# A change to a kernel

A Trainium2 kernel in Tile for eight cores. Each change is traced through the code before it is run; then its result is given, and at the end why.

## The inputs

From the reference program:

~~~python
D_MODEL = 1024
BATCH = 1
SEQ = 1024
DEPTH = 1
N_MEM = 256
D_MIX = D_MODEL
POOL_WIDTH = D_MIX // 4
POOL_WINDOWS = (2, 4, 8, 16)
POOL_GROUP = POOL_WIDTH // 4
CONV_WIDTH = D_MIX // 4
CONV_KSIZE = 31
NSA_WIDTH = D_MIX - POOL_WIDTH - CONV_WIDTH
HEAD_DIM = 64
N_HEADS = NSA_WIDTH // HEAD_DIM
N_KV = 2
Q_PER_KV = N_HEADS // N_KV
KV_WIDTH = N_KV * HEAD_DIM
CMP_LEN = 32
CMP_STRIDE = 16
CMP_HIDDEN = 256
SEL_BLOCK = 64
N_SELECT = 16
WINDOW = 512
Q_BLOCK = 128
N_BRANCH = 3
N_BUCKETS = 32
MAX_EXACT = 16
MAX_DISTANCE = 128
XA_HEADS = 4
XA_HEAD_DIM = D_MODEL // XA_HEADS
D_FF = 4 * D_MODEL
EPS = 1e-6
NEG_INF = -1e30
FORCE = 1e30
IN_SPLITS = (POOL_WIDTH, 2 * CONV_WIDTH, NSA_WIDTH, 6 * KV_WIDTH, N_HEADS * N_BRANCH)
D_IN = POOL_WIDTH + 2 * CONV_WIDTH + NSA_WIDTH + 6 * KV_WIDTH + N_HEADS * N_BRANCH
kernel_name = 'hybrid_pool_conformer_nsa_decoder'
~~~

The reference program's inputs, by name, type and shape, before any split over the cores:

~~~text
x: bfloat16 [1, 1024, 1024]
mem: bfloat16 [1, 256, 1024]
rel_bias: bfloat16 [32, 8]
mix_pre_g: bfloat16 [1, 1024]
mix_post_g: bfloat16 [1, 1024]
w_in: bfloat16 [1, 1024, 2072]
pool_w: bfloat16 [1, 4, 64, 64]
pool_scale: bfloat16 [1, 256]
conv_w: bfloat16 [1, 31, 256]
conv_b: bfloat16 [1, 256]
conv_ln_g: bfloat16 [1, 256]
conv_ln_b: bfloat16 [1, 256]
conv_pw: bfloat16 [1, 256, 256]
cmp_k_pos: bfloat16 [1, 32, 64]
cmp_k_w1: bfloat16 [1, 2048, 256]
cmp_k_w2: bfloat16 [1, 256, 64]
cmp_v_pos: bfloat16 [1, 32, 64]
cmp_v_w1: bfloat16 [1, 2048, 256]
cmp_v_w2: bfloat16 [1, 256, 64]
w_out: bfloat16 [1, 1024, 1024]
xa_pre_g: bfloat16 [1, 1024]
xa_post_g: bfloat16 [1, 1024]
mem_g: bfloat16 [1, 1024]
xa_wq: bfloat16 [1, 1024, 1024]
xa_wk: bfloat16 [1, 1024, 1024]
xa_wv: bfloat16 [1, 1024, 1024]
xa_wo: bfloat16 [1, 1024, 1024]
mlp_pre_g: bfloat16 [1, 1024]
mlp_post_g: bfloat16 [1, 1024]
mlp_w1: bfloat16 [1, 1024, 4096]
mlp_w2: bfloat16 [1, 4096, 1024]
~~~

## The kernel

This version passes the check below. Parts that the changes do not touch are left out, as marked.

~~~python
import contextlib
import itertools
import math
import numpy as np
import ml_dtypes
from concourse import bass, mybir
BF = mybir.dt.bfloat16
F32 = mybir.dt.float32
ACT = mybir.ActivationFunctionType
ALU = mybir.AluOpType
AX = mybir.AxisListType
NEG = -1e30
EPS = 1e-6
ALL8 = ("core_a", "core_b", "hbm")
def input_shard_spec():
    cols = (None, None, ALL8)
    head = ("core_a", "core_b")
    hcols = (None, None, head)
    return {"x": (None, ALL8, None), "xa_wq": hcols, "xa_wk": hcols, "xa_wv": hcols, "xa_wo": (None, head, None), "mem": (None, "hbm", None),
            "mlp_w1": cols, "mlp_w2": (None, ALL8, None)}
def _bucket(n):
    n = np.maximum(n, 0)
    nf = np.maximum(n, 1).astype(np.float32)
    large = 16 + (np.log(nf / np.float32(16)) / np.float32(math.log(128 / 16)) * np.float32(16)).astype(np.int32)
    return np.where(n < 16, n, np.minimum(large, 31))
def _onehot(dist):
    b = _bucket(dist)
    e = np.zeros((33,) + dist.shape, np.float32)
    for i in range(32):
        e[i] = (b == i)
    e[31] -= 1.0
    ok = dist >= 0
    e[:, ~ok] = 0.0
    e[32] = ~ok
    return e
def kernel(tc, ins, outs):
    nc = tc.nc
    bf16 = ml_dtypes.bfloat16
    P = 128
    GRP = [list(range(8))]
# ... lines 41 to 43 left out
    q = np.arange(128)
    m3 = np.where(q[None, :] > q[:, None], 0.0, NEG).astype(np.float32)
    c128 = np.concatenate([ident, anti, m3, swap], 1).astype(bf16)
    e_near = _onehot(255 - np.arange(384))
    e_cmp = _onehot(q[None, :] - 16 * np.arange(46, 63)[:, None] + 865).reshape(33, -1)
    c33 = np.concatenate([e_near, e_cmp], 1).astype(bf16)
    mtab = np.concatenate([np.full(896, NEG), np.zeros(1024)]).astype(np.float32).astype(bf16)
# ... lines 51 to 53 left out
    rbase = 1.0 / win
    rfirst = 1.0 / np.minimum(t1[None, :], win[:, None])
    rc_tab = np.stack([rfirst] + [np.repeat(rbase[:, None], 128, 1)] * 7)
    rc_tab = rc_tab.reshape(8, 2, 128, 128).transpose(0, 2, 1, 3).reshape(8, 128, 256).astype(np.float32)
    d_c128 = nc.inline_tensor(c128, name="kc128")
# ... lines 59 to 62 left out
    wrow = nc.dram_tensor("wrow", [8, 384], BF)
    g_ = lambda n: ins[n][0]
    x, mem, out = ins["x"][0], ins["mem"][0], outs[0][0]
    mm = nc.tensor.matmul
    tr = nc.tensor.transpose
    V, A, G, S = nc.vector, nc.scalar, nc.gpsimd, nc.sync
    with contextlib.ExitStack() as top:
        keep = top.enter_context(tc.sbuf_pool(name="keep", bufs=1))
        psH = top.enter_context(tc.psum_pool(name="psH", bufs=1))
        psO = top.enter_context(tc.psum_pool(name="psO", bufs=1))
        psGs = contextlib.ExitStack()
        psG = psGs.enter_context(tc.psum_pool(name="psG", bufs=2))
        psF = psGs.enter_context(tc.psum_pool(name="psF", bufs=2))
        G_ = lambda: psG.tile([P, 1024], F32, name="G")
        Hb = psH.tile([P, 1024], BF, name="H")
        turn = [0]
        def H_():
            turn[0] ^= 1
            return Hb[:, 512 * turn[0]:512 * turn[0] + 512]
        O_ = lambda: psO.tile([P, 512], F32, name="O")
        F_ = lambda: psF.tile([P, 512], F32, name="F")
        def FB_():
            return F_()[:].bitcast(BF)
        early = contextlib.ExitStack()
        ep = early.enter_context(tc.sbuf_pool(name="ep", bufs=1, side="right"))
        e2 = early.enter_context(tc.sbuf_pool(name="e2", bufs=2, side="right"))
        e3 = early.enter_context(tc.sbuf_pool(name="e3", bufs=3, side="right"))
        e4 = early.enter_context(tc.sbuf_pool(name="e4", bufs=4, side="right"))
        pws = contextlib.ExitStack()
        pw = pws.enter_context(tc.sbuf_pool(name="pw", bufs=1))
        xo = keep.tile([P, 1024], BF, name="xo")
        S.dma_start(out=xo[:], in_=x)
        gB = pw.tile([P, 1024], BF, name="gB")
        A.dma_start(out=gB[:], in_=ins["mix_pre_g"][0:1, :].broadcast_to([P, 1024]))
        cst = keep.tile([P, 512], BF, name="cst")
        A.dma_start(out=cst[:], in_=d_c128[:, :])
        I, J, M3, SW = (cst[:, 128 * i:128 * i + 128] for i in range(4))
        w_in = g_("w_in").rearrange("(k p) n -> p k n", p=P)
        win_t = pw.tile([P, 8, 2072], BF, name="win_t")
        def load_w(c0, c1, k0=0, k1=8):
            return S.dma_start(out=win_t[:, k0:k1, c0:c1], in_=w_in[:, k0:k1, c0:c1])
        rb = ep.tile([33, 8], BF, name="rb")
        e33 = pw.tile([33, 384 + 17 * 128], BF, name="e33")
        rbs = pw.tile([32, 8], BF, name="rbs")
# ... lines 107 to 110 left out
        vec = pw.tile([64, 128], BF, name="vec")
        vec2 = ep.tile([24, 128], BF, name="vec2")
        cw = g_("conv_w")
        S.dma_start(out=vec[0:62, :], in_=cw.rearrange("t (b c) -> b t c", b=2))
        PSC, G_XA, G_MEM, G_MLP = 62, 64, 72, 80
# ... lines 116 to 124 left out
        wz = keep.tile([P, 128], BF, name="wz")
        V.memset(wz[:], 0.0)
        nhalf = keep.tile([P, 1], F32, name="nhalf")
# ... lines 128 to 130 left out
        warm = ep.tile([P, 1], F32, name="warm")
        A.activation(warm[:], nhalf[:], ACT.Exp)
        def spin(n, pin=False):
            t = F_()
            for i in range(n):
                one = mm(t[:, 0:512].rearrange("p (a b) -> p a b", a=4), lhsT=wz[:, 0:128], rhs=wz[:].unsqueeze(1).broadcast_to([P, 4, 128]), start=True, stop=True)
                if pin and i == 0:
                    tc.keep_in_program_order(one)
        def zero(t2d):
            G.memset(t2d.bitcast(F32), 0.0)
        kvall = ep.tile([P, 15, 512], BF, name="kvall")
        callt = ep.tile([P, 15, 16], BF, name="callt")
        mallA = keep.tile([P, 8, 1024], BF, name="mallA")
        mallB = keep.tile([P, 8, 1024], BF, name="mallB")
        qpad = ep.tile([P, 8, 128], BF, name="qpad")
        hal = ep.tile([P, 9, 256], BF, name="hal")
        zero(hal[:, 0, :])
        kx = [ep.tile([P, 1728], BF, name=f"kx{g}") for g in range(2)]
# ... lines 149 to 153 left out
        biasc = ep.tile([P, 8, 64], BF, name="biasc")
        zero(biasc[:].rearrange("p a b -> p (a b)"))
        def rstd_of(ss, n, pool, name, parts=P):
            r = pool.tile([parts, 1], F32, name=name)
            G.tensor_scalar(r[:], ss, 1.0 / n, EPS, op0=ALU.mult, op1=ALU.add)
            G.tensor_tensor(r[:], r[:], nhalf[0:parts, :], op=ALU.pow)
            return r
        ssx = ep.tile([P, 1], F32, name="ssx")
        A.activation(G_()[:], xo[:], ACT.Square, accum_out=ssx[:])
        rx = rstd_of(ssx[:], 1024, ep, "rx")
        xn = gB
# ... lines 165 to 168 left out
        wsb = ep.tile([8, 384], BF, name="wsb")
        V.tensor_copy(wsb[:], bn[0:8, 0:384])
        S.dma_start(out=wrow[:, :], in_=wsb[:])
        near = ep.tile([P, 8, 256], BF, name="near")
        vecT = keep.tile([P, 88], F32, name="vecT")
        for i in range(2):
            V.tensor_scalar(xn[:, 512 * i:512 * i + 512], xn[:, 512 * i:512 * i + 512], rx[:], None, op0=ALU.mult)
        hT = ep.tile([P, 8, 160], BF, name="hT")
        for i in range(2):
# ... lines 178 to 182 left out
            if i == 0:
                V.tensor_copy(dst, src)
            else:
                A.copy(dst, src)
        c1 = contextlib.ExitStack()
        cc = c1.enter_context(tc.collective(replica_groups=GRP, shared_outs=[kvall[:, 7:15, :], hal[:, 1:9, :], callt[:, 7:15, :], mallA[:], mallB[:]], sems=5))
        def gather(dst, src, i):
            inc = cc.remote_dma_broadcast_einops(dst, src, remote_sem=cc.sems[i], repeat="R p f -> S p R f")
            cc.wait_inc(cc.sems[i], inc, acquire=[dst])
        hls = ep.tile([P, 256], BF, name="hls")
# ... lines 193 to 197 left out
        kvs = ep.tile([P, 512], BF, name="kvs")
        kv, vv_ = F_(), O_()
        for k in range(8):
            for s, c0 in enumerate((1536, 1792)):
# ... lines 202 to 206 left out
        mark = ep.tile([1, 1], F32, name="mark")
        with tc.manual_schedule(engines={mybir.EngineType.Pool}):
            gather(kvall[:, 7:15, :], kvs[:], 0)
            sent = G.memset(mark[:], 0.0)
# ... lines 211 to 213 left out
        bdp = [ep.tile([P, 128], BF, name=f"bdp{b}") for b in range(2)]
        for b in range(2):
            zero(bdp[b][:])
        onesr = ep.tile([1, 128], BF, name="onesr")
        G.memset(onesr[:], 2.0)
        def behind(one, other):
            tc.add_manual_dep(one.ins, other.ins.name, mybir.DependencyInfo(mybir.DependencyClass.NoSync, mybir.DependencyReason.DATA), reason="engine order")
            return one
        def after(dma, other):
            tc.add_manual_dep(dma.ins, other.ins.name, mybir.DependencyInfo(mybir.DependencyClass.Sync, mybir.DependencyReason.DATA), reason="queue order")
            return dma
# ... lines 225 to 228 left out
        posr = ep.tile([32, 128], BF, name="posr")
        wbuf = ep.tile([P, 8192], BF, name="wbuf")
        cw1 = [wbuf[:, 4096 * i:4096 * i + 4096].rearrange("p (c n) -> p c n", n=256) for i in range(2)]
        cw2 = [ep.tile([P, 2, 64], BF, name=f"cw2{i}") for i in range(2)]
        for i, n in enumerate(("k", "v")):
            S.dma_start(out=posr[16 * i:16 * i + 16, :], in_=g_(f"cmp_{n}_pos").rearrange("(a b) d -> a (b d)", b=2))
        for i, n in enumerate(("k", "v")):
            after(S.dma_start(out=cw1[i], in_=g_(f"cmp_{n}_w1").rearrange("(c p) n -> p c n", p=P)), sent)
            after(S.dma_start(out=cw2[i][:], in_=g_(f"cmp_{n}_w2").rearrange("(c p) n -> p c n", p=P)), sent)
        after(load_w(0, 768, 0, 4), sent)
        after(load_w(0, 768, 4, 8), sent)
        for i, n in enumerate(["xa_pre_g", "mem_g", "mlp_pre_g"]):
            after(S.dma_start(out=vec2[8 * i:8 * i + 8, :], in_=g_(n).rearrange("(a b) -> a b", b=128)), sent)
        rc = ep.tile([P, 2, 128], F32, name="rc")
        after(S.dma_start(out=rc[:].rearrange("p a b -> p (a b)"), in_=d_rc[bass.ds(pid, 1), :, :].rearrange("a p b -> p (a b)")), sent)
        pw_ = g_("pool_w")
        for b in range(2):
            after(S.dma_start(out=bdp[b][0:64, 0:64], in_=pw_[2 * b]), sent)
            after(S.dma_start(out=bdp[b][64:128, 64:128], in_=pw_[2 * b + 1]), sent)
        cb = ep.tile([1, 256], BF, name="cb")
        after(S.dma_start(out=cb[:], in_=ins["conv_b"][:, :]), sent)
        diag = ep.tile([P, 2, 31, 128], BF, name="diag")
        def tap(eng, i):
            b, t = divmod(i, 31)
            if eng is A:
                A.activation(diag[:, b, t, :], I, ACT.Copy, scale=vecT[:, i:i + 1])
            else:
                eng.tensor_scalar(diag[:, b, t, :], I, vecT[:, i:i + 1], None, op0=ALU.mult)
        oq = G_()
        for j in range(4):
            for k in range(8):
                for g in range(2):
                    c0 = 768 + 256 * g + 64 * j
                    mm(oq[64 * g:64 * g + 64, 128 * j:128 * j + 128], lhsT=win_t[:, k, c0:c0 + 64], rhs=hT[:, k, 32:160], start=(k == 0), stop=(k == 7))
        for k in range(8):
            mm(oq[:, 512:536], lhsT=hT[:, k, 32:160], rhs=win_t[:, k, 2048:2072], start=(k == 0), stop=(k == 7))
        bw = F_()
        for j in range(17):
            mm(bw[:, 8 * j:8 * j + 8], lhsT=e33[:, 384 + 128 * j:512 + 128 * j], rhs=rb[:, :], start=True, stop=True)
        V.tensor_copy(biasc[:, :, 47:64], bw[:, 0:136].rearrange("p (j h) -> p h j", h=8))
        A.mul(qpad[0:64, 0:4, :].rearrange("p a b -> p (a b)"), oq[0:64, 0:512], 0.125)
        V.tensor_scalar(qpad[64:128, 4:8, :].rearrange("p a b -> p (a b)"), oq[64:128, 0:512], 0.125, None, op0=ALU.mult)
        gate = ep.tile([P, 3, 8], F32, name="gate")
        A.activation(gate[:], oq[:, 512:536].rearrange("p (h b) -> p b h", b=3), ACT.Tanh, scale=0.5)
        V.tensor_scalar(gate[:], gate[:], 0.5, 0.5, op0=ALU.mult, op1=ALU.add)
        mixT = keep.tile([P, 8, 128], BF, name="mixT")
        hc = ep.tile([P, 2, 160], BF, name="hc")
        cs = ep.tile([P, 16], BF, name="cs")
        blk = ep.tile([P, 2, 16, 16], BF, name="blk")
        us = [ep.tile([P, 160], F32, name=f"u{b}") for b in range(2)]
        def compress_keys():
            okc, okw = F_(), F_()
            for i in range(2):
                for k in range(8):
                    mm(okc[:, 160 * i:160 * i + 160], lhsT=win_t[:, k, 1280 + 128 * i:1408 + 128 * i], rhs=hT[:, k, :], start=(k == 0), stop=(k == 7))
                if i == 0:
                    yield
            okc3 = okc[:, 0:320].rearrange("p (i t) -> p i t", i=2)
            kcT = ep.tile([P, 2, 160], BF, name="kcT")
            kp = ep.tile([P, 2, 2, 160], BF, name="kp")
            A.copy(kcT[:], okc3)
            behind(V.tensor_copy(kp[0:64, :, 0, :], okc3[0:64]), kw0)
            V.tensor_copy(kp[64:128, :, 1, 0:159], okc3[64:128, :, 1:160])
            yield
            mm(okw[:, 0:320], lhsT=SW, rhs=kcT[:].rearrange("p i t -> p (i t)"), start=True, stop=True)
            okw3 = okw[:, 0:320].rearrange("p (i t) -> p i t", i=2)
            A.copy(kp[0:64, :, 1, :], okw3[0:64])
            V.tensor_copy(kp[64:128, :, 0, 0:159], okw3[64:128, :, 1:160])
            yield
            tp = FB_()
            tr(tp[:, 0:32], posr[:, :], I[0:32, 0:32])
            posT = ep.tile([P, 32], BF, name="posT")
            behind(V.tensor_copy(posT[:], tp[:, 0:32]), kw0)
            for i in range(2):
                for c8 in range(2):
                    o_ = 16 + 16 * c8
                    for g in range(2):
                        src = kp[:, i, g, o_:o_ + 128].rearrange("p (b c h) -> p c b h", c=8, h=2)[:, :, :, 0]
                        V.tensor_tensor(blk[:, i, 8 * c8:8 * c8 + 8, 8 * g:8 * g + 8], src,
                                        posT[:, 16 * i + 8 * c8:16 * i + 8 * c8 + 8].unsqueeze(2).broadcast_to([P, 8, 8]), op=ALU.add)
            yield
        def projections():
            pu = F_()
            for b in range(2):
                for k in range(8):
                    mm(pu[:, 160 * b:160 * b + 160], lhsT=win_t[:, k, 128 * b:128 * b + 128], rhs=hT[:, k, :], start=(k == 0), stop=(k == 7))
                A.copy(us[b][:], pu[:, 160 * b:160 * b + 160])
                yield
            for b in range(2):
                pa = F_()
                for hf, c0 in enumerate((256 + 128 * b, 512 + 128 * b)):
                    for k in range(8):
                        mm(pa[:, 160 * hf:160 * hf + 160], lhsT=win_t[:, k, c0:c0 + 128], rhs=hT[:, k, :], start=(k == 0), stop=(k == 7))
                    if hf == 0:
                        yield
                tg = e2.tile([P, 160], F32, name="tg")
                A.activation(tg[:], pa[:, 160:320], ACT.Tanh, scale=0.5)
                V.scalar_tensor_tensor(hc[:, b, :], tg[:], 1.0, pa[:, 0:160], op0=ALU.add, op1=ALU.mult)
                yield
        def compress():
            oh = F_()
            for i in range(2):
                for hh in range(2):
                    c0 = 32 * i + 16 * hh
                    for c in range(16):
                        mm(oh[:, c0:c0 + 16], lhsT=cw1[i][:, c, 128 * hh:128 * hh + 128], rhs=blk[:, i, c, :], start=(c == 0), stop=(c == 15))
                    yield
            z = ep.tile([P, 64], F32, name="z")
            z2 = ep.tile([P, 64], F32, name="z2")
            V.tensor_copy(z[:], oh[:, 0:64])
            V.tensor_tensor(z2[:], z[:], z[:], op=ALU.mult)
            V.tensor_scalar(z2[:], z2[:], 0.044715, 1.0, op0=ALU.mult, op1=ALU.add)
            V.tensor_tensor(z2[:], z2[:], z[:], op=ALU.mult)
            A.activation(z2[:], z2[:], ACT.Tanh, scale=math.sqrt(2 / math.pi))
            yield
            hid = ep.tile([P, 64], BF, name="hid")
            V.scalar_tensor_tensor(hid[:], z2[:], 1.0, z[:], op0=ALU.add, op1=ALU.mult)
            yield
            o = F_()
            for i in range(2):
                for g in range(2):
                    for hh in range(2):
                        c0 = 32 * i + 16 * hh + 8 * g
                        mm(o[64 * g:64 * g + 64, 8 * i:8 * i + 8], lhsT=cw2[i][:, hh, :], rhs=hid[:, c0:c0 + 8], start=(hh == 0), stop=(hh == 1))
            A.mul(cs[:], o[:, 0:16], 0.5)
            gather(callt[:, 7:15, :], cs[:], 1)
            yield
        def pool_mix():
            dfs = []
            for b in range(2):
                s = [us[b]]
                for i in range(2 + 2 * b):
                    d = 1 << i
                    n = ep.tile([P, 160], F32, name=f"s{i}")
                    lo = (2 << i) - 1
                    V.tensor_tensor(n[:, lo:160], s[-1][:, lo:160], s[-1][:, lo - d:160 - d], op=ALU.add)
                    s.append(n)
                mean = e2.tile([P, 128], F32, name="mean")
                V.tensor_tensor(mean[0:64, :], s[-2][0:64, 32:160], rc[0:64, b, :], op=ALU.mult)
                V.tensor_tensor(mean[64:128, :], s[-1][64:128, 32:160], rc[64:128, b, :], op=ALU.mult)
                df = e2.tile([P, 128], BF, name="df")
                V.tensor_tensor(df[:], mean[:], us[b][:, 32:160], op=ALU.subtract)
                dfs.append(df)
                yield
            op_ = F_()
            for b in range(2):
                mm(op_[:, 128 * b:128 * b + 128], lhsT=bdp[b][:], rhs=dfs[b][:], start=True, stop=True)
                A.activation(mixT[:, b, :], op_[:, 128 * b:128 * b + 128], ACT.Copy, scale=vecT[:, PSC + b:PSC + b + 1])
            yield
        def conv_mix():
            for i in range(62):
                tap((V, A, V)[i % 3], i)
            yield
            ocv = F_()
            for b in range(2):
                for t in range(31):
                    mm(ocv[:, 128 * b:128 * b + 128], lhsT=hc[:, b, 2 + t:130 + t], rhs=diag[:, b, t, :], start=(t == 0), stop=False)
                    if t % 8 == 7:
                        yield
                mm(ocv[:, 128 * b:128 * b + 128], lhsT=onesr[:], rhs=cb[:, 128 * b:128 * b + 128], start=False, stop=True)
            st = ep.tile([P, 6], F32, name="st")
            mv = ep.tile([P, 2], F32, name="mv")
            V.bn_stats(st[:], ocv[:, 0:256])
            V.bn_aggr(mv[:], st[:])
            rl = ep.tile([P, 1], F32, name="rl")
            G.tensor_scalar(rl[:], mv[:, 1:2], 4.0 * EPS, None, op0=ALU.add)
            G.tensor_tensor(rl[:], rl[:], nhalf[:], op=ALU.pow)
            yield
            cv = e2.tile([P, 256], F32, name="cv")
            V.tensor_scalar(cv[:], ocv[:, 0:256], mv[:, 0:1], rl[:], op0=ALU.subtract, op1=ALU.mult)
            V.tensor_tensor(cv[:], cv[:], lng[:], op=ALU.mult)
            V.tensor_tensor(cv[:], cv[:], lnb[:], op=ALU.add)
            th2 = e2.tile([P, 256], F32, name="cv")
            A.activation(th2[:], cv[:], ACT.Tanh, scale=0.5)
            yield
            sl = ep.tile([P, 256], BF, name="sl")
            V.scalar_tensor_tensor(sl[:], th2[:], 1.0, cv[:], op0=ALU.add, op1=ALU.mult)
            yield
            tsl = FB_()
            for b in range(2):
                tr(tsl[:, 128 * b:128 * b + 128], sl[:, 128 * b:128 * b + 128], I)
            slT = ep.tile([P, 256], BF, name="slT")
            V.tensor_copy(slT[:], tsl[:, 0:256])
            yield
            opw = F_()
            for b in range(2):
                for k in range(2):
                    mm(opw[:, 128 * b:128 * b + 128], lhsT=pwt[:, k, 128 * b:128 * b + 128], rhs=slT[:, 128 * k:128 * k + 128], start=(k == 0), stop=(k == 1))
            A.mul(mixT[:, 2:4, :].rearrange("p a b -> p (a b)"), opw[:, 0:256], 0.5)
            yield
        mT = ep.tile([P, 8, 128], BF, name="mT")
        kvT = ep.tile([P, 2, 2, 128], BF, name="kvT")
        wqT = ep.tile([P, 2, 1024], BF, name="wqT")
        msA = mT
        msB = wqT[:, 0]
        memt = ep.tile([P, 1024], BF, name="memt")
        wkv = wbuf[:, 0:6144].rearrange("p (w k n) -> p w k n", w=3, k=8)
        woh = wbuf[:, 6144:8192].rearrange("p (k n) -> p k n", k=2)
        lng = ep.tile([P, 256], BF, name="lng")
        lnb = ep.tile([P, 256], BF, name="lnb")
        after(S.dma_start(out=lng[:], in_=ins["conv_ln_g"][0:1, :].broadcast_to([P, 256])), sent)
        after(S.dma_start(out=lnb[:], in_=ins["conv_ln_b"][0:1, :].broadcast_to([P, 256])), sent)
        pwt = ep.tile([P, 2, 256], BF, name="pwt")
        after(S.dma_start(out=pwt[:], in_=g_("conv_pw").rearrange("(k p) n -> p k n", p=P)), sent)
        after(S.dma_start(out=memt[:], in_=mem), sent)
        def memkv():
            for i, n in enumerate(("xa_wk", "xa_wv", "xa_wq")):
                S.dma_start(out=wkv[:, i], in_=g_(n).rearrange("(k p) n -> p k n", p=P))
            S.dma_start(out=woh, in_=g_("xa_wo").rearrange("(k p) n -> p k n", p=P))
            vt = FB_()
            tr(vt[:, 0:24], vec2[:, :], I[0:24, 0:24])
            V.tensor_copy(vecT[:, 64:88], vt[:, 0:24])
            ssm = e2.tile([P, 1], F32, name="ssm")
            A.activation(wqT[:, 0], memt[:], ACT.Square, accum_out=ssm[:])
            rm = rstd_of(ssm[:], 1024, e2, "rm")
            yield
            V.tensor_scalar(memt[:], memt[:], rm[:], None, op0=ALU.mult)
            for i in range(2):
                for hf in range(2):
                    t = FB_()
                    for k in range(4):
                        tr(t[:, 128 * k:128 * k + 128], wkv[:, 2, 4 * hf + k, 128 * i:128 * i + 128], I)
                    (A.copy if hf else V.tensor_copy)(wqT[:, i, 512 * hf:512 * hf + 512], t[:, 0:512])
                    yield
            for hf in range(2):
                t = FB_()
                for k in range(4):
                    kk = 4 * hf + k
                    tr(t[:, 128 * k:128 * k + 128], memt[:, 128 * kk:128 * kk + 128], I)
                V.tensor_tensor(mT[:, 4 * hf:4 * hf + 4, :], t[:, 0:512].rearrange("p (k t) -> p k t", k=4),
                                vecT[:, G_MEM + 4 * hf:G_MEM + 4 * hf + 4].unsqueeze(2).broadcast_to([P, 4, 128]), op=ALU.mult)
                yield
            for w in range(2):
                om = F_()
                for i in range(2):
                    for k in range(8):
                        mm(om[:, 128 * i:128 * i + 128], lhsT=wkv[:, w, k, 128 * i:128 * i + 128], rhs=mT[:, k, :], start=(k == 0), stop=(k == 7))
                A.copy(kvT[:, w].rearrange("p i t -> p (i t)"), om[:, 0:256])
                yield
            for hf in range(2):
                om = F_()
                for k in range(4):
                    kk = 4 * hf + k
                    for i in range(2):
                        mm(om[:, 128 * k:128 * k + 128], lhsT=wqT[:, i, 128 * kk:128 * kk + 128], rhs=kvT[:, 0, i, :], start=(i == 0), stop=(i == 1))
                V.tensor_tensor(msA[:, 4 * hf:4 * hf + 4, :], om[:].rearrange("p (k t) -> p k t", k=4),
                                vecT[:, G_XA + 4 * hf:G_XA + 4 * hf + 4].unsqueeze(2).broadcast_to([P, 4, 128]), op=ALU.mult)
                if hf == 0:
                    yield
            gather(mallA[:], msA[:].rearrange("p k t -> p (k t)"), 2)
            yield
            for n in range(2):
                om = F_()
                for i in range(2):
                    mm(om[:], lhsT=kvT[:, 1, i, :], rhs=woh[:, i, 512 * n:512 * n + 512], start=(i == 0), stop=(i == 1))
                (V.tensor_copy if n else A.copy)(msB[:, 512 * n:512 * n + 512], om[:])
                if n == 0:
                    yield
            gather(mallB[:], msB, 3)
            yield
        def wload(pool, ap):
            t = pool.tile([P, 4096], BF, name="w")
            v = t[:].rearrange("p (k n) -> p k n", k=ap.shape[1])
            S.dma_start(out=v, in_=ap)
            return v
        def wload2(n, pool):
            v = g_(n).rearrange("(k p) n -> p k n", p=P)
            return [wload(pool, v[:, 4 * i:4 * i + 4, :]) for i in range(2)]
        gpost = []
        def load_post(n):
            t = keep.tile([P, 1024], BF, name=n)
            after(S.dma_start(out=t[:], in_=ins[n][0:1, :].broadcast_to([P, 1024])), sent)
            gpost.append(t)
        load_post("mix_post_g")
        def drain(g):
            for _ in g:
                pass
        V.tensor_copy(hT[:, :, 0:32], hal[:, bass.ds(pidv, 1), :].rearrange("p a (k t) -> p (a k) t", t=32))
        vs = ep.tile([P, 8, 128], BF, name="vs")
        vw = ep.tile([P, 5, 128], BF, name="vw")
        def rel(eng, idx, dst, p0, p1, c0, first, n):
            return (eng.copy if eng is A else eng.tensor_copy)(dst, kvall[p0:p1, bass.ds(idx + first, n), c0:c0 + 128])
        for g, eng, idx in ((0, V, pidv), (1, G, pidg)):
            r = slice(64 * g, 64 * g + 64)
            rel(eng, idx, kf[g][r, :].rearrange("p (a b) -> p a b", b=128), 64 * g, 64 * g + 64, 0, 0, 8)
            last = rel(eng, idx, kw[g][r, :].rearrange("p (a b) -> p a b", b=128), 64 * g, 64 * g + 64, 128, 3, 5)
            if g == 0:
                kw0 = last
                rel(A, pida, vs[:], 0, 128, 256, 0, 8)
                rel(A, pida, vw[:], 0, 128, 384, 3, 5)
        spin(18, pin=True)
        drain(compress_keys())
        negm = ep.tile([P, 3, 8], F32, name="negm")
        sums = ep.tile([P, 3, 8], F32, name="sums")
        rcp = ep.tile([P, 3, 8], F32, name="rcp")
        onat = ep.tile([P, 512], BF, name="onat")
        O = O_()
        ocs = ep.tile([P, 512], F32, name="ocs")
        class Unit:
            def __init__(self, h, br):
                self.h, self.br = h, br
                self.lo, self.hi = (0, 1024) if br == 0 else (128, 768)
                self.n = (self.hi - self.lo) // 128
            def score(self):
                h, g = self.h, self.h // 4
                s = self.s = G_()
                for _ in range(self.spins):
                    mm(s[:, 0:512].rearrange("p (a b) -> p a b", a=4), lhsT=wz[:, 0:128], rhs=wz[:].unsqueeze(1).broadcast_to([P, 4, 128]), start=True, stop=True)
                if self.br == 0:
                    mm(s[:, 0:512], lhsT=qpad[:, h, :], rhs=kf[g][:, 0:512], start=True, stop=True)
                    mm(s[:, 512:1024], lhsT=qpad[:, h, :], rhs=kf[g][:, 512:1024], start=True, stop=False)
                    self.scored = mm(s[:, 768:1024], lhsT=J, rhs=near[:, h, :], start=False, stop=True)
                else:
                    mm(s[:, 128:512], lhsT=qpad[:, h, :], rhs=kw[g][:, 0:384], start=True, stop=False)
                    mm(s[:, 128:256], lhsT=I, rhs=M3, start=False, stop=True)
                    mm(s[:, 512:768], lhsT=qpad[:, h, :], rhs=kw[g][:, 384:640], start=True, stop=False)
                    self.scored = mm(s[:, 512:768], lhsT=J, rhs=near[:, h, :], start=False, stop=True)
            def rowmax(self):
                self.maxed = V.tensor_reduce(negm[:, 1 + self.br, self.h:self.h + 1], self.s[:, self.lo:self.hi], axis=AX.X, op=ALU.max, negate=True)
            def exp(self):
                b, h = 1 + self.br, self.h
                self.p = e4.tile([P, 1024], BF, name="p")
                A.activation(self.p[:, 0:128 * self.n], self.s[:, self.lo:self.hi], ACT.Exp, bias=negm[:, b, h:h + 1], accum_out=sums[:, b, h:h + 1])
            def recip(self):
                b, h = 1 + self.br, self.h
                one = V.reciprocal(rcp[:, b, h:h + 1], sums[:, b, h:h + 1])
                if self.next:
                    behind(one, self.next.maxed)
            def scale(self):
                b, h = 1 + self.br, self.h
                p = self.p[:, 0:128 * self.n]
                G.tensor_scalar(p, p, rcp[:, b, h:h + 1], gate[:, b, h:h + 1], op0=ALU.mult, op1=ALU.mult)
            def transposes(self):
                self.pt = e3.tile([P, 1024], BF, name="pt")
                ahead = self.next.next.next if self.next and self.next.next else None
                for r in range(self.n):
                    one = tr(Hb[:, 128 * r:128 * r + 128], self.p[:, 128 * r:128 * r + 128], I)
                    if ahead and r == 0:
                        behind(one, ahead.scored)
                c = 512 if self.br == 0 else 256
                V.tensor_copy(self.pt[:, 0:c], Hb[:, 0:c])
                A.copy(self.pt[:, c:128 * self.n], Hb[:, c:128 * self.n])
            def pv(self):
                if self.br == 0:
                    return
                h, g = self.h, self.h // 4
                for u, vv in ((self.full, vs), (self, vw)):
                    for r in range(u.n):
                        mm(O[:, 64 * h:64 * h + 64], lhsT=u.pt[:, 128 * r:128 * r + 128], rhs=vv[:, r, 64 * g:64 * g + 64],
                           start=(u.br == 0 and r == 0), stop=(u.br == 1 and r == u.n - 1))
        class CmpUnit:
            def score(self):
                for g in range(2):
                    V.tensor_copy(kc[g][64 * g:64 * g + 64, :].rearrange("p (a b) -> p a b", b=8), callt[64 * g:64 * g + 64, bass.ds(pidv, 8), 0:8])
                vcr = ep.tile([P, 64], BF, name="vcr")
                V.tensor_copy(vcr[:].rearrange("p (a b) -> p a b", b=8), callt[:, bass.ds(pidv, 8), 8:16])
                t = H_()
                self.vc = ep.tile([P, 128], BF, name="vc")
                for hf in range(2):
                    tr(t[64 * hf:64 * hf + 64, 0:128], vcr[:], I)
                V.tensor_copy(self.vc[:], t[:, 0:128])
                s = self.s = F_()
                for h in range(8):
                    mm(s[:, 64 * h:64 * h + 64], lhsT=qpad[:, h, :], rhs=kc[h // 4][:, :], start=(h == 0), stop=False)
                mm(s[:, 0:512], lhsT=I, rhs=biasc[:].rearrange("p h j -> p (h j)"), start=False, stop=True)
            def rowmax(self):
                s3 = self.s[:, 0:512].rearrange("p (h j) -> p h j", j=64)
                m = ep.tile([P, 8], F32, name="mc")
                V.tensor_reduce(m[:], s3, axis=AX.X, op=ALU.max)
                V.tensor_scalar(m[:], m[:], -1e20, None, op0=ALU.max)
                self.sc = ep.tile([P, 8, 64], F32, name="sc")
                V.tensor_tensor(self.sc[:], s3, m[:].unsqueeze(2).broadcast_to([P, 8, 64]), op=ALU.subtract)
            def exp(self):
                self.p = ep.tile([P, 8, 64], BF, name="pc")
                A.activation(self.p[:], self.sc[:], ACT.Exp)
            def recip(self):
                V.tensor_reduce(sums[:, 0, :], self.p[:], axis=AX.X, op=ALU.add)
                V.tensor_scalar(sums[:, 0, :], sums[:, 0, :], 1e-30, None, op0=ALU.max)
                V.reciprocal(rcp[:, 0, :], sums[:, 0, :])
            def scale(self):
                G.tensor_tensor(rcp[:, 0, :], rcp[:, 0, :], gate[:, 0, :], op=ALU.mult)
                G.tensor_tensor(self.p[:], self.p[:], rcp[:, 0, :].unsqueeze(2).broadcast_to([P, 8, 64]), op=ALU.mult)
            def transposes(self):
                t = H_()
                p2 = self.p[:].rearrange("p h j -> p (h j)")
                for i in range(4):
                    tr(t[:, 128 * i:128 * i + 128], p2[:, 128 * i:128 * i + 128], I)
                self.pt = ep.tile([P, 512], BF, name="pct")
                V.tensor_copy(self.pt[:], t[:])
            def pv(self):
                o = [F_(), F_()]
                for h in range(8):
                    r = slice(64 * (h % 2), 64 * (h % 2) + 64)
                    c0 = 64 * (h // 2)
                    mm(o[h % 2][:, c0:c0 + 64], lhsT=self.pt[r, 128 * (h // 2):128 * (h // 2) + 128], rhs=self.vc[r, 64 * (h // 4):64 * (h // 4) + 64], start=True, stop=True)
                for hf in range(2):
                    A.copy(ocs[:].rearrange("p (a b d) -> p b a d", b=2, d=64)[:, hf], o[hf][:, 0:256].rearrange("p (a d) -> p a d", d=64))
        def half_out(g):
            V.tensor_tensor(onat[:, 256 * g:256 * g + 256], O[:, 256 * g:256 * g + 256], ocs[:, 256 * g:256 * g + 256], op=ALU.add)
            tt = H_()
            for i in range(2):
                tr(tt[:, 128 * i:128 * i + 128], onat[:, 256 * g + 128 * i:256 * g + 128 * i + 128], I)
            V.tensor_copy(mixT[:, 4 + 2 * g:6 + 2 * g, :].rearrange("p a b -> p (a b)"), tt[:, 0:256])
        units = [Unit(h, br) for h in range(8) for br in range(2)]
        for f, w in zip(units[0::2], units[1::2]):
            w.full = f
        for i, u in enumerate(units):
            u.next = units[i + 1] if i + 1 < len(units) else None
            u.spins = 3 if i < 3 else 2 if i > 11 else 0
        units.append(CmpUnit())
        NU = len(units)
        def alternate(*gens):
            live = list(gens)
            while live:
                for g in list(live):
                    try:
                        yield next(g)
                    except StopIteration:
                        live.remove(g)
        filler = itertools.chain(compress(), projections(), alternate(itertools.chain(pool_mix(), conv_mix()), memkv()))
        steps = [0, 0, 0, 1, 1, 2, 1, 1, 1, 1, 2] + [3] * 20
        with tc.manual_schedule(engines={mybir.EngineType.PE}):
            for i in range(NU + 5):
                at = lambda d: units[i - d] if 0 <= i - d < NU else None
                if at(0):
                    at(0).score()
                if at(3):
                    at(3).recip()
                    at(3).scale()
                if at(1):
                    at(1).rowmax()
                if at(2):
                    at(2).exp()
                if at(4):
                    at(4).transposes()
                if at(5):
                    at(5).pv()
                for _ in range(steps[i]):
                    next(filler, None)
            drain(filler)
        pws.close()
        wp = top.enter_context(tc.sbuf_pool(name="wp", bufs=2, reuse_waits="tile"))
        wout = wload2("w_out", wp)
        load_post("xa_post_g")
        half_out(0)
        half_out(1)
        c1.close()
        early.close()
        lp = top.enter_context(tc.sbuf_pool(name="lp", bufs=1, side="right", reuse_waits="tile"))
        lp2 = top.enter_context(tc.sbuf_pool(name="lp2", bufs=2, side="right", reuse_waits="tile"))
        load_post("mlp_post_g")
        w1s = wload(lp, g_("mlp_w1").rearrange("(k p) n -> p k n", p=P))
        w2t = lp.tile([P, 4096], BF, name="w2")
        w2s = w2t[:].rearrange("p (k n) -> p k n", k=4)
        S.dma_start(out=w2s, in_=g_("mlp_w2").rearrange("(k p) n -> p k n", p=P))
        psGs.close()
        psM = top.enter_context(tc.psum_pool(name="psM", bufs=6, reuse_waits="tile"))
        M_ = lambda: psM.tile([P, 512], F32, name="M")
        MB_ = lambda: M_()[:].bitcast(BF)
        def spin(n, lhsT, rhs):
            t = M_()
            for _ in range(n):
                mm(t[:], lhsT=lhsT, rhs=rhs, start=True, stop=True)
        def postnorm(s, g, res, name):
            jk = lp2.tile([P, 1024], BF, name="jk")
            ss = lp.tile([P, 2], F32, name="ss" + name)
            yg = lp2.tile([P, 1024], F32, name="yg")
            for i in range(2):
                c = slice(512 * i, 512 * i + 512)
                A.activation(jk[:, c], s[i][:], ACT.Square, scale=1.0 / 32, accum_out=ss[:, i:i + 1])
                V.tensor_tensor(yg[:, c], s[i][:], g[:, c], op=ALU.mult)
            r = lp.tile([P, 1], F32, name="r" + name)
            G.tensor_scalar(r[:], ss[:, 0:1], ss[:, 1:2], EPS, op0=ALU.add, op1=ALU.add)
            G.tensor_tensor(r[:], r[:], nhalf[:], op=ALU.pow)
            xb = lp.tile([P, 1024], BF, name="xb" + name)
# ... lines 704 to 707 left out
        def prestd(xf, name):
            jk = lp2.tile([P, 1024], BF, name="jk")
            ss = lp.tile([P, 1], F32, name="pss" + name)
            A.activation(jk[:], xf[:], ACT.Square, accum_out=ss[:])
            return rstd_of(ss[:], 1024, lp, "pr" + name)
        def transposes(xb, dst_of):
            for hf in range(2):
                t = MB_()
                for k in range(4):
                    kk = 4 * hf + k
                    tr(t[:, 128 * k:128 * k + 128], xb[:, 128 * kk:128 * kk + 128], I)
                for i, cp in enumerate((V.tensor_copy, A.copy)):
                    kk = 4 * hf + 2 * i
                    dst, view = dst_of(kk)
                    cp(dst, view(t[:, 256 * i:256 * i + 256]))
# ... lines 723 to 730 left out
        xT = lp.tile([P, 8, 128], BF, name="xT")
        transposes(xb, lambda k: (xT[:, k:k + 2, :].rearrange("p k t -> p (k t)"), lambda a: a))
        xs = [M_(), M_()]
        def xa_score(n, k):
            mm(xs[n][:].rearrange("p (r t) -> p r t", r=4), lhsT=xT[:, k, :], rhs=mallA[:, 4 * n:4 * n + 4, 128 * k:128 * k + 128], start=(k == 0), stop=(k == 7))
# ... lines 736 to 742 left out
        x1 = lp.tile([P, 1024], F32, name="x1")
        V.scalar_tensor_tensor(x1[:], yg[:], r[:], xo[:], op0=ALU.mult, op1=ALU.add)
        rq = prestd(x1, "a")
        nrq = lp.tile([P, 1], F32, name="nrq")
        G.tensor_scalar(nrq[:], rq[:], -1.0 / 16, None, op0=ALU.mult)
        G.tensor_scalar(rq[:], rq[:], 1.0 / 16, None, op0=ALU.mult)
        mx = lp.tile([P, 4], F32, name="mx")
        sx = lp.tile([P, 4], F32, name="sx")
        px = lp.tile([P, 1024], BF, name="px")
        pxT = lp.tile([P, 1024], BF, name="pxT")
        y = []
        def xa_soft(h):
            s = xs[h // 2][:, 256 * (h % 2):256 * (h % 2) + 256]
            c = slice(256 * h, 256 * h + 256)
            V.tensor_reduce(mx[:, h:h + 1], s, axis=AX.X, op=ALU.max)
            V.tensor_tensor(mx[:, h:h + 1], mx[:, h:h + 1], nrq[:], op=ALU.mult)
            A.activation(px[:, c], s, ACT.Exp, bias=mx[:, h:h + 1], scale=rq[:], accum_out=sx[:, h:h + 1])
        def xa_norm(h):
            c = slice(256 * h, 256 * h + 256)
            V.reciprocal(sx[:, h:h + 1], sx[:, h:h + 1])
            V.tensor_scalar(px[:, c], px[:, c], sx[:, h:h + 1], None, op0=ALU.mult)
            t = MB_()
            for i in range(2):
                tr(t[:, 128 * i:128 * i + 128], px[:, 256 * h + 128 * i:256 * h + 128 * i + 128], I)
            V.tensor_copy(pxT[:, c], t[:, 0:256])
        def xa_out(h):
            if h == 0:
                y.extend([O_(), M_()])
            for k in (2 * h, 2 * h + 1):
                for n in range(2):
                    mm(y[n][:], lhsT=pxT[:, 128 * k:128 * k + 128], rhs=mallB[:, k, 512 * n:512 * n + 512], start=(k == 0), stop=(k == 7))
# ... lines 774 to 781 left out
        for k in range(8):
            (V, G)[k % 2].tensor_scalar(w1s[:, k, :], w1s[:, k, :], vecT[:, G_MLP + k:G_MLP + k + 1], None, op0=ALU.mult)
        NQ = 4
        TC = P // NQ
        xT2 = lp.tile([P, NQ, 8, TC], BF, name="xT2")
        transposes(xb, lambda k: (xT2[:, :, k:k + 2, :], lambda a: a.rearrange("p (k q t) -> p q k t", k=2, q=NQ)))
        spin(10, pxT[:, 896:1024], mallB[:, 7, 0:512])
        xall = [lp.tile([P, 8, 8, TC], BF, name=f"xall{q}") for q in range(NQ)]
        yin = [lp.tile([P, 8, 8, TC], BF, name=f"yin{q}") for q in range(NQ)]
        oallt = lp.tile([P, 8, 1024], BF, name="oallt")
        xo3 = lp.tile([P, 1024], BF, name="xo3")
        gp2 = gpost[2]
        x2 = lp.tile([P, 1024], F32, name="x2")
        def mlp(cc):
# ... lines 796 to 799 left out
            def hidden(q):
                h = lp2.tile([P, 4, 8 * TC], BF, name="hid")
                for i in range(2):
                    s = M_()
                    for j in range(2):
                        for k in range(8):
                            c0 = 256 * i + 128 * j
                            mm(s[:, 256 * j:256 * j + 256], lhsT=w1s[:, k, c0:c0 + 128], rhs=xall[q][:, :, k, :], start=(k == 0), stop=(k == 7))
                    rr = lp2.tile([P, 512], F32, name="rr")
                    A.activation(rr[:], s[:], ACT.Relu)
                    V.tensor_tensor(h[:, 2 * i:2 * i + 2, :].rearrange("p a b -> p (a b)"), rr[:], rr[:], op=ALU.mult)
                return h
            def partial(q, h):
                ys = lp2.tile([P, 8, 8, TC], BF, name="ys")
                for c2 in range(4):
# ... lines 815 to 821 left out
                    if c2 % 2:
                        A.copy(dst, src)
                    else:
                        V.tensor_copy(dst, src)
                inc = cc.remote_dma_broadcast_einops(yin[q][:].rearrange("p r c t -> p r (c t)"), ys[:].rearrange("p r c t -> p r (c t)"),
                                                     remote_sem=cc.sems[NQ + q], rearrange="R p S f -> S p R f")
                cc.wait_inc(cc.sems[NQ + q], inc, acquire=[yin[q][:]])
            def reduce(q, t):
                rows = slice(TC * q, TC * q + TC)
                o = M_()
                for r_ in range(8):
                    mm(o[:, 0:256], lhsT=I, rhs=yin[q][:, r_].rearrange("p c t -> p (c t)"), start=(r_ == 0), stop=(r_ == 7))
                yr = lp2.tile([P, 256], BF, name="yr")
                V.tensor_copy(yr[:], o[:, 0:256])
                for ct in range(8):
                    c0 = 128 * (ct % 4)
                    tr(t[ct // 4][rows, c0:c0 + 128], yr[:, TC * ct:TC * ct + TC], I)
            def finish(q0, q1, t, i):
                rows = slice(TC * q0, TC * q1)
                jk = lp2.tile([P, 1024], BF, name="jk")
                ss = lp2.tile([P, 2], F32, name="ssq")
                yg = lp2.tile([P, 1024], F32, name="yg")
                for hf in range(2):
                    for eng, h in ((A, hf), (V, 1 - hf)):
                        cs_ = slice(512 * h, 512 * h + 512)
                        src = t[h][rows, 0:512]
                        if eng is A:
                            A.activation(jk[rows, cs_], src, ACT.Square, scale=1.0 / 32, accum_out=ss[rows, h:h + 1])
                        else:
                            V.tensor_tensor(yg[rows, cs_], src, gp2[rows, cs_], op=ALU.mult)
                r = lp2.tile([P, 1], F32, name="rfin")
# ... lines 853 to 860 left out
            jk = lp2.tile([P, 1024], BF, name="jk")
            ms2 = lp.tile([P, 1], F32, name="ms2")
            A.activation(jk[:], x2[:], ACT.Square, scale=1.0 / 32, accum_out=ms2[:])
            er4 = lp.tile([P, 1], F32, name="er4")
            G.tensor_scalar(ms2[:], ms2[:], EPS, None, op0=ALU.add)
            G.tensor_tensor(er4[:], ms2[:], ms2[:], op=ALU.mult)
            G.tensor_scalar(er4[:], er4[:], EPS, None, op0=ALU.mult)
            h1 = hidden(1)
            partial(0, h0)
# ... lines 870 to 884 left out
            finish(3, 4, tC, 2)
        with tc.collective(replica_groups=GRP, shared_outs=[t_[:] for t_ in xall + yin] + [oallt[:]], sems=2 * NQ + 3) as cc2:
            mlp(cc2)
~~~

## The check

Each version is built for the chip and then run in the instruction-level simulator with its race detector on. The run must end, and the outputs must be finite and agree with the reference within bounds. A version can fail by a data race, a semaphore race, a deadlock, NaN or inf, wrong values, a read of memory that it has not written, or a refusal by the build. The simulator fills memory that was never written with NaN and refuses most reads of bytes that still belong to an earlier tile. Tile gives a tile its slot at its first write; tiles of one tag take their slots in the order in which the code first writes them, while other ready work may be reordered; a deadlock over slots is found when the kernel is built.

## Change 1, to the kernel above

~~~diff
--- before.py
+++ after.py
@@ -254,6 +254,8 @@
                 A.activation(diag[:, b, t, :], I, ACT.Copy, scale=vecT[:, i:i + 1])
             else:
                 eng.tensor_scalar(diag[:, b, t, :], I, vecT[:, i:i + 1], None, op0=ALU.mult)
+        for i in range(62):
+            tap((V, A, V)[i % 3], i)
         oq = G_()
         for j in range(4):
             for k in range(8):
@@ -287,7 +289,7 @@
             kcT = ep.tile([P, 2, 160], BF, name="kcT")
             kp = ep.tile([P, 2, 2, 160], BF, name="kp")
             A.copy(kcT[:], okc3)
-            behind(V.tensor_copy(kp[0:64, :, 0, :], okc3[0:64]), kw0)
+            V.tensor_copy(kp[0:64, :, 0, :], okc3[0:64])
             V.tensor_copy(kp[64:128, :, 1, 0:159], okc3[64:128, :, 1:160])
             yield
             mm(okw[:, 0:320], lhsT=SW, rhs=kcT[:].rearrange("p i t -> p (i t)"), start=True, stop=True)
@@ -298,7 +300,7 @@
             tp = FB_()
             tr(tp[:, 0:32], posr[:, :], I[0:32, 0:32])
             posT = ep.tile([P, 32], BF, name="posT")
-            behind(V.tensor_copy(posT[:], tp[:, 0:32]), kw0)
+            V.tensor_copy(posT[:], tp[:, 0:32])
             for i in range(2):
                 for c8 in range(2):
                     o_ = 16 + 16 * c8
@@ -376,9 +378,6 @@
                 A.activation(mixT[:, b, :], op_[:, 128 * b:128 * b + 128], ACT.Copy, scale=vecT[:, PSC + b:PSC + b + 1])
             yield
         def conv_mix():
-            for i in range(62):
-                tap((V, A, V)[i % 3], i)
-            yield
             ocv = F_()
             for b in range(2):
                 for t in range(31):
@@ -503,6 +502,8 @@
         def drain(g):
             for _ in g:
                 pass
+        region = contextlib.ExitStack()
+        region.enter_context(tc.manual_schedule(engines={mybir.EngineType.PE, mybir.EngineType.DVE}))
         V.tensor_copy(hT[:, :, 0:32], hal[:, bass.ds(pidv, 1), :].rearrange("p a (k t) -> p (a k) t", t=32))
         vs = ep.tile([P, 8, 128], BF, name="vs")
         vw = ep.tile([P, 5, 128], BF, name="vw")
@@ -517,7 +518,9 @@
                 rel(A, pida, vs[:], 0, 128, 256, 0, 8)
                 rel(A, pida, vw[:], 0, 128, 384, 3, 5)
         spin(18, pin=True)
-        drain(compress_keys())
+        ck = compress_keys()
+        next(ck)
+        next(ck)
         negm = ep.tile([P, 3, 8], F32, name="negm")
         sums = ep.tile([P, 3, 8], F32, name="sums")
         rcp = ep.tile([P, 3, 8], F32, name="rcp")
@@ -645,27 +648,27 @@
                         yield next(g)
                     except StopIteration:
                         live.remove(g)
-        filler = itertools.chain(compress(), projections(), alternate(itertools.chain(pool_mix(), conv_mix()), memkv()))
-        steps = [0, 0, 0, 1, 1, 2, 1, 1, 1, 1, 2] + [3] * 20
-        with tc.manual_schedule(engines={mybir.EngineType.PE}):
-            for i in range(NU + 5):
-                at = lambda d: units[i - d] if 0 <= i - d < NU else None
-                if at(0):
-                    at(0).score()
-                if at(3):
-                    at(3).recip()
-                    at(3).scale()
-                if at(1):
-                    at(1).rowmax()
-                if at(2):
-                    at(2).exp()
-                if at(4):
-                    at(4).transposes()
-                if at(5):
-                    at(5).pv()
-                for _ in range(steps[i]):
-                    next(filler, None)
-            drain(filler)
+        filler = itertools.chain(ck, compress(), projections(), alternate(itertools.chain(pool_mix(), conv_mix()), memkv()))
+        steps = [0, 1, 1, 1, 1, 2, 1, 1, 1, 1, 2] + [3] * 20
+        for i in range(NU + 5):
+            at = lambda d: units[i - d] if 0 <= i - d < NU else None
+            if at(0):
+                at(0).score()
+            if at(3):
+                at(3).recip()
+                at(3).scale()
+            if at(1):
+                at(1).rowmax()
+            if at(2):
+                at(2).exp()
+            if at(4):
+                at(4).transposes()
+            if at(5):
+                at(5).pv()
+            for _ in range(steps[i]):
+                next(filler, None)
+        drain(filler)
+        region.close()
         pws.close()
         wp = top.enter_context(tc.sbuf_pool(name="wp", bufs=2, reuse_waits="tile"))
         wout = wload2("w_out", wp)
~~~

### Trace

1. The hunks, in order.
 - After `tap`: 62 taps are issued before `oq`. They write `diag`, read `I` and `vecT[:, i:i+1]`, and run on V and A.
 - In `compress_keys`: two `behind(..., kw0)` edges are dropped, on `kp[0:64, :, 0, :]` and `posT`.
 - In `conv_mix`: the tap loop and its `yield` are removed, so the generator has one step fewer.
 - Before the `hT[:, :, 0:32]` copy: `region` opens `tc.manual_schedule` over PE and DVE.
 - `drain(compress_keys())` becomes two `next(ck)` calls.
 - The filler chain starts with `ck`, `steps` changes at indices 1 and 2, the PE-only region goes, and `region.close()` follows `drain(filler)`.
 - Shared resources: `psF` with `bufs=2` and tag "F", `psG` with `bufs=2`, `Hb`, `O`.

2. Early taps. Does `vecT[:, 0:62]` have data by then? The visible write, `V.tensor_copy(vecT[:, 64:88], ...)`, covers only columns 64 to 87. The write of the low columns is in left-out lines. No left-out line lies between `tap` and the old use in `conv_mix`, so that write already precedes the new place. `diag` is declared just above `tap`, and its operands are SBUF, legal for V and A. `conv_mix` reads `diag` afterwards, so Tile orders the reads. This closes.

3. Dropped edges. `behind` adds a NoSync edge, used for engine order only. The data dependencies on `okc` and on `tp` remain tracked, and the DVE region now puts the `kw` copy first in any case. No data order is lost.

4. Edges that remain inside the region. `recip` of unit i-3 is placed behind `self.next.maxed`, that is, unit i-2, whose `rowmax` ran at trip i-1. `transposes` of unit i-4 is placed behind `ahead.scored` of unit i-1, scored one trip earlier. Both targets precede their users in code order, so neither edge contradicts program order.

5. `ck` steps. `compress_keys` has four yields: after the first projection, after `kp`, after `okw`, after `blk`. Two are taken before the loop, and trips 1 and 2 take the other two. At trip 3 `ck` ends and `compress()` starts, which reads `blk` after its writes. `okc` and `okw` occupy two F slots; `tp` takes the slot of `okc`, whose readers are earlier in code. No stall forms here.

6. Filler position by trip, counted from trip 3: the running totals are 1, 2, 4, 5, 6, 7, 8, 10 at trips 3 to 10, then 13, 16, 19, 22, 25, 28 at trips 11 to 16. `compress` has 7 yields and `projections` has 6, so total 13 ends both at trip 11. The alternating part has steps a1 to a3 at trip 12, a4 to a6 at 13, a7 to a9 at 14, a10 to a12 at 15, a13 to a15 at 16, and a16 to a18 at 17. Odd steps belong to the pool and convolution chain, even ones to `memkv`.

7. Convolution chain. `pool_mix` gives three yields: a1, a3, a5. `conv_mix` now starts at a7 (trip 14) with `ocv = F_()` and its first eight taps. Yields come at t = 7, 15, 23 for each b, that is a7, a9, a11, a13, a15, a17. At a19 the statistics are issued. At a21 (trip 18) `V.tensor_scalar(cv[:], ocv[:, 0:256], ...)` is the last read of `ocv`. So `ocv` holds one F slot from trip 14 to trip 18.

8. `memkv` steps. m1 is a2; m2 to m5 are the four `wqT` blocks (a4, a6, a8, a10); m6 and m7 are the two `mT` blocks (a12, a14). So m7 falls in trip 16. It does `t = FB_()`, four transposes, then `V.tensor_tensor(mT[:, 4 * hf:4 * hf + 4, :], t[:, 0:512]...`.

9. Compression unit. `units` has 17 entries and `CmpUnit` is index 16. Its `score` runs at trip 16, before the filler: `s = self.s = F_()` and nine matmuls. The readers of `s` are in `rowmax`: `V.tensor_reduce(m[:], s3, ...)` and `V.tensor_tensor(self.sc[:], s3, ...)`. `rowmax` is `at(1)`, so it is issued at trip 17, after the trip-16 filler.

10. Are there enough F slots at trip 16? The pool has two. Slot one holds `ocv` (until trip 18), slot two holds `s` (until trip 17). m7 needs a third tile at its first transpose, so that transpose must wait for a release. `ocv` cannot be released first, because its remaining matmuls (a15, a17, a19) come later on PE, which the region keeps in code order. Only the release of `s` could serve.

11. Can `s` be released? Its last reader is the DVE `tensor_tensor` of trip 17. With DVE in the manual region, DVE follows code order too, and m7's `V.tensor_tensor` into `mT` stands before that reader. That instruction reads `t`, which the blocked transposes must write. PE waits on the slot of `s`, the slot waits on DVE's `rowmax`, and DVE waits on m7's multiply, which waits on PE. The cycle is closed.

12. Does the old code show the same demand without a cycle? There `ocv` began at a9, still trip 14, and m7 was also a14, so three tiles were wanted as well. But only PE was held to code order; DVE could take the ready `rowmax` ahead of m7's multiply and free `s`. The count agrees with the passing version, and the new DVE order is what removes the escape.

13. Remaining places. `psG` keeps two score tiles: unit i is scored at trip i, after unit i-2's `exp` at trip i minus nothing earlier than the same trip. That `exp` is on A, which is not in the region, and its `rowmax` on V was issued at trip i-1, so it closes. `half_out` is outside the region. The pinned `spin` now lies inside a manual region, and its effect on the builder cannot be read from the printed lines.

14. Weighing. No unwritten read or unordered access was found. The cycle in step 11 does not depend on timing: both engines' orders are fixed and the pool has two slots. The forecast is a deadlock over the F slots, found when the kernel is built.

Verdict before the run: it deadlocks (chance of passing: 5 in 100).

### Result

The version deadlocked.

~~~text
concourse.bass_interp.DeadlockException: Deadlock detected!
Tile F_1197 (needed by I-1198, InstMatmult from kernel.py::456) is waiting for a slot of tag 'F' (without tag= or offset=, a tile's tag is its name) of pool 'psF' (bufs=2); all of that tag's slots are held by F_1071, F_1142.
If the tiles on a line above must be live at the same time, raise bufs= for their tag or give some of them another tag.
Core 0, ins I-1199, InstMatmult from kernel.py::456 deadlocked waiting for instruction I-1198, InstMatmult from kernel.py::456 to start in instruction I-1199
Core 0, ins I-1200, InstMatmult from kernel.py::456 deadlocked waiting for instruction I-1199, InstMatmult from kernel.py::456 to start in instruction I-1200
Core 0, ins I-1202, InstTensorTensor from kernel.py::457 deadlocked waiting for instruction I-1199, InstMatmult from kernel.py::456 to complete in instruction I-1202
Core 0, ins I-1202, InstTensorTensor from kernel.py::457 deadlocked waiting for instruction I-1200, InstMatmult from kernel.py::456 to complete in instruction I-1202
Core 0, ins I-1202, InstTensorTensor from kernel.py::457 deadlocked waiting for instruction I-1198, Inst
~~~

## Trying a fix

Step 11 found this. F_1197 is m7's `t`, needed by transpose I-1198; I-1202 is its multiply into `mT`. By the issue order, holders F_1071 and F_1142 are `ocv` and CmpUnit's `s`. One repair is to put `rowmax` before m7 in DVE order. The printed message is cut.

~~~diff
--- before.py
+++ after.py
@@ -650,5 +650,5 @@
                         live.remove(g)
         filler = itertools.chain(ck, compress(), projections(), alternate(itertools.chain(pool_mix(), conv_mix()), memkv()))
-        steps = [0, 1, 1, 1, 1, 2, 1, 1, 1, 1, 2] + [3] * 20
+        steps = [0, 1, 1, 1, 1, 2, 1, 1, 1, 1, 2] + [3] * 5 + [1, 5] + [3] * 13
         for i in range(NU + 5):
             at = lambda d: units[i - d] if 0 <= i - d < NU else None
~~~

Trip 16 now issues only a13, which writes the `ocv` already held. Trip 17 issues `rowmax` before a14 to a18, so `s` is free for m7, and trip 18 begins at a19 as before. Later `memkv` tiles pass one at a time through that slot, and `ocv` is read out before the two tiles of CmpUnit's `pv` at trip 21. No data order changes; the remaining risk is a later fault that the deadlock hid. Chance of passing: 88 in 100.

The patched version passed the check.

The run confirms that `rowmax` ahead of a14 in DVE order removes the deadlock, and that no second fault lay behind it in this check; the patched version was not run on a chip. The patch cures the fault and adds no dependency. It keeps the early taps and both engines in the region. It gives up a14 and a15 as filler in trip 16; both move to trip 17. "Only a13" is true of the filler alone.

## Why change 1 failed

The message gives the slot rule: a third tile of a `bufs=2` tag waits for a release. The link through DVE follows from `tc.manual_schedule`, which the change widened to `mybir.EngineType.DVE`. Before the change only PE was held to code order, so DVE could run the ready `rowmax` ahead of the multiply that was still waiting for its transposes.

On a chip. The build stops while the instructions are being ordered, so no program exists and nothing reaches a chip.

The trace in hindsight. The forecast was right. Step 11 decided it, with steps 6 to 10 supplying the trips; their counts (a14 in trip 16, `ocv` until a21) hold when recounted. Step 13 is false in "after unit i-2's `exp`": in trip i the code writes `at(0).score()` before `at(2).exp()`. Its conclusion survives, because that `exp` runs on A and its `rowmax` was written in trip i-1. Step 2 rested on a left-out write of `vecT`, and step 13 left open the pinned `spin` inside the region. The patched version keeps both the early taps and that `spin` and passes, so both doubts are settled for this check.

To carry over. When a change fixes the code order of one more engine, list for each tag the tiles that are live at each first write. Where a new tile must wait because all `bufs=` slots are held, check that the reads on that engine which free a slot for it are written before the first instruction on that engine that depends on the waiting tile.
